# A change to a kernel

A Trainium2 kernel in raw Bass. Each change is traced through the code before it is run; then its result is given, and at the end why.

## The inputs

From the reference program:

~~~python
D_MODEL = 2048
BATCH = 1
SEQ = 256
DEPTH = 2
N_A_LAYERS = DEPTH // 2
N_B_LAYERS = DEPTH - N_A_LAYERS
RMS_EPS = 1e-6
L2_EPS = 1e-6
NEG_INF = -1e30
FORCE_SCORE = 1e4
GDN_QK_HEADS = 16
GDN_V_HEADS = 32
GDN_HEAD_DIM = 128
GDN_QK_DIM = GDN_QK_HEADS * GDN_HEAD_DIM
GDN_V_DIM = GDN_V_HEADS * GDN_HEAD_DIM
GDN_CONV_DIM = 2 * GDN_QK_DIM + GDN_V_DIM
GDN_CONV = 4
GDN_CHUNK = 64
GDN_IN_DIM = GDN_CONV_DIM + GDN_V_DIM + 2 * GDN_V_HEADS
NSA_HEADS = 16
NSA_KV_GROUPS = 4
NSA_HEADS_PER_GROUP = NSA_HEADS // NSA_KV_GROUPS
NSA_HEAD_DIM = 128
NSA_Q_DIM = NSA_HEADS * NSA_HEAD_DIM
NSA_IN_DIM = NSA_Q_DIM + 3 * NSA_HEADS
NSA_KV_DIM = 6 * NSA_KV_GROUPS * NSA_HEAD_DIM
CMP_BLOCK = 32
CMP_STRIDE = 16
CMP_HIDDEN = 256
SEL_BLOCK = 64
SEL_COUNT = 16
WINDOW = 512
Q_BLOCK = 128
SEL_RATIO = SEL_BLOCK // CMP_STRIDE
SEL_OVERLAP_W = (1.0, 2.0, 2.0, 2.0, 1.0)
FFN_HIDDEN = -(-8 * D_MODEL // (3 * 256)) * 256
kernel_name = "yoco_gdn_nsa_hybrid"
~~~

The reference program's inputs, by name, type and shape:

~~~text
x: float32 [1, 256, 2048]
mixer_norm_g: float32 [2, 2048]
ffn_norm_g: float32 [2, 2048]
ffn_w_gate_up: float32 [2, 2048, 11264]
ffn_w_down: float32 [2, 5632, 2048]
gdn_w_in: float32 [1, 2048, 12352]
gdn_conv_w: float32 [1, 4, 8192]
gdn_a_log: float32 [1, 32]
gdn_dt_bias: float32 [1, 32]
gdn_out_norm_g: float32 [1, 128]
gdn_w_out: float32 [1, 4096, 2048]
kv_norm_g: float32 [2048]
kv_w: float32 [2048, 3072]
cmp_pos: float32 [32, 128]
cmp_w1_k: float32 [4096, 256]
cmp_w2_k: float32 [256, 128]
cmp_w1_v: float32 [4096, 256]
cmp_w2_v: float32 [256, 128]
nsa_w_in: float32 [1, 2048, 2096]
nsa_w_out: float32 [1, 2048, 2048]
final_norm_g: float32 [2048]
~~~

## The kernel

This version passes the check below. Parts that the changes do not touch are left out, as marked.

~~~python
import concourse.bass as bass
from concourse import mybir
from contextlib import ExitStack
P = 128
SEQ, DM = 256, 2048
NT = SEQ // P
KT = DM // P
COLS = 512
CHK = 4
CHUNK = CHK * COLS
PIECE = CHUNK // 2
WS = 4
HEADS = 32
GROUPS = 8
# ... lines 15 to 23 left out
C_GDN = 16 * GROUPS
# ... lines 25 to 37 left out
MORE = 8 * (FBLK - 1)
RING = 6
O_FFN0 = 2 * B_FFN0
O_KV, O_CMP, O_ATT, O_FFN1 = [2 * b + MORE for b in (B_KV, B_CMP, B_ATT, B_FFN1)]
O_END = 2 * CHUNKS + 2 * MORE
def surplus(o):
    return MORE * ((o >= O_KV - 8) + (o >= O_END - 8))
K_ID, K_TRI, K_ONE = [P * i for i in range(3)]
K_EPS = 3 * P
K_NH = K_EPS + 1
K_EARLY = 3 * P + 16
K_CAP, K_STRT, K_M1, K_M1T, K_LV = [K_EARLY + P * i for i in range(5)]
K_I32 = K_LV + QUADS * 32
K_C1 = K_I32 + 32
K_D1 = K_C1 + 32
K_D0 = K_D1 + P
K_CD = K_D1 + 2 * P
K_CV = K_CD + NT * CB
K_SL = K_CV + NT * CB
K_END = K_SL + 16
A_CONV, A_GAIN = 0, GROUPS * 32
A_ALOG = A_GAIN + 5 * KT
A_DT = A_ALOG + HEADS
A_ONG = A_DT + HEADS
A_POS = A_ONG + 1
A_END = A_POS + CMPB
GW = 36
AW = 28
# ... lines 66 to 77 stand in the diff
            {16 + n + n // 2 * 2: ("z", n) for n in range(8)} | {18 + n + n // 2 * 2: ("out", n) for n in range(8)}
    slots, part, n = {}, None, 0
    for word in GDN_PIECES[it].split():
        if word.isdigit():
            slots[int(word)], n = (part, n), n + 1
        else:
            part, n = word.rstrip("0123456789"), int(word.lstrip("abcdefghijklmnopqrstuvwxyz") or 0)
    return slots
def gdn_accs():
# ... lines 87 to 93 stand in the diff
                turn = 1 - turn
            accs[it, part, n] = turn
    return accs
ACCS = gdn_accs()
def gdn_acc(it, part, n):
    return ACCS.get((it, part, n), 0) if isinstance(it, int) and it in GDN_PIECES else GDN_ACC.get(part, 0)
GDN_PAIR = {"gates1": 0, "gates1b": 0, "gates2": 0, "qk_t": 1, "ss": 1, "k_t": 0, "kkqk": 1, "v_t": 1, "v_t2": 1,
            "nw": 1, "ru": 0, "v0": 1, "s": 0, "ks": 1, "v1": 0, "o": 0, "o_t": 1}
for _lv in range(LEVELS):
    GDN_PAIR |= {f"y{_lv}": 0, f"t{_lv}": 1}
def gdn_table(which, text):
    return sorted([(int(hs), name, GDN_PAIR.get(name), which) for hs, *names in (line.split() for line in
                  text.strip().split("\n")) for name in names], key=lambda e: e[0])
SOLVE_STEPS = gdn_table(SOLVE, """
    0 y0
    1 t0
    2 u0 conv_v0a
    3 y1 conv_v0b
    4 t1
    5 u1 conv_v1a y2 strict conv_v1b
    7 silu_v t2 u2
    10 y3
    11 t3 u3
    13 y4
    14 t4
    15 u4 v_t2 y5
    16 t5 u5 nw
    18 ru
    19 v0
    20 s
    21 ks
    22 v1 fill
    23 o
    26 osum
# ... lines 128 to 149 stand in the diff
    7 dif
    9 qk_t conv_qk0a
    11 conv_qk0b conv_qk1a
    12 conv_qk1b
    16 silu_qk
    17 squares
    18 ss
    19 decay
    22 qkn
    23 v_t beta
    24 qk1
    25 kkqk
    28 k_t
    29 nr init masks""")
FIRST_STEPS = gdn_table(ONCE, """
    8 gates1
    10 gates1b
    13 gates2""") + gdn_table(PREP, """
    8 qk_t conv_qk0a conv_qk0b
    9 conv_qk1a
    11 conv_qk1b
    12 silu_qk
    14 squares
    17 ss fill factors qkn
    20 v_t dif k_t
    21 beta kkqk decay
    22 qk1 nr init
    23 masks""")
SOLVE_1 = gdn_table(SOLVE, """
    0 y0
    1 t0
    2 u0 conv_v0a
    3 y1 conv_v0b
    4 t1
    5 u1 conv_v1a y2 strict conv_v1b
    7 silu_v t2 u2
    10 y3
    11 t3 u3
# ... lines 188 to 192 left out
    19 v0
    21 s
    23 ks v1
    24 o fill osum
    27 oscale
    31 o_t""")
PREP_1 = gdn_table(PREP, """
    1 factors
    9 dif qk_t conv_qk0a
    11 conv_qk0b conv_qk1a
    13 conv_qk1b
    16 silu_qk
    17 squares decay
    18 ss
    21 qkn
    22 beta
    23 v_t
    25 qk1
    26 kkqk k_t
    28 nr init
    29 masks""")
SOLVE_7 = gdn_table(SOLVE, """
    0 y0
    1 t0
    2 u0 conv_v0a
    3 y1 conv_v0b
    4 t1
    5 u1 conv_v1a y2 strict conv_v1b
    7 silu_v t2 u2
    10 y3
    11 t3 u3
    13 y4
    14 t4
# ... lines 226 to 236 stand in the diff
    9 dif qk_t conv_qk0a
    11 conv_qk0b conv_qk1a
    15 conv_qk1b
    16 silu_qk squares
    18 decay ss
    21 qkn
    22 beta
    24 v_t qk1
    25 kkqk
    26 k_t nr init
    28 masks""")
# ... lines 248 to 254 stand in the diff
    return [(name, p, which) for h, name, p, which in table if h == hs]
def att_run(part, g, lo=0, hi=8):
    return [(part, g, n) for n in range(lo, hi)]
ATT_ORDER = [piece for part, g in (("q", 0), ("q", 1), ("q", 2), ("out", 0), ("q", 3), ("out", 1), ("out", 2), ("out", 3))
             for piece in att_run(part, g)]
ATT_COUNTS = (8, 12, 12, 12, 10, 10)
ATT_PIECES = [ATT_ORDER[sum(ATT_COUNTS[:it]):sum(ATT_COUNTS[:it + 1])] for it in range(len(ATT_COUNTS))]
ATT_BASE = [sum(len(p) for p in ATT_PIECES[:it]) for it in range(len(ATT_PIECES))]
ATT_PAIR = {"gates": 0, "gates_f": 0, "sc1a": 0, "sc0a": 1, "sc1b": 0, "sc0b": 1, "pt1a": 0, "pt0a": 1, "pva": 0,
            "ptc": 1, "pvc": 1, "pt1b": 0, "pt0b": 1, "pvb": 0, "o_t": 0, "q_t": 1}
def att_table(text):
    return [(int(at), name, ATT_PAIR.get(name)) for at, *names in (line.split() for line in text.strip().split("\n"))
            for name in names]
ATT_ONCE = att_table("""
    7 gates
    8 q_t gates_f""")
ATT_CHAIN_1 = att_table("""
    0 sc1a mx1a sc0a sc1b mx0a scc
    3 scs sc0b
    4 mx1b mx0b pt0a pt1a
    6 ptc
    7 pva
    8 pt1b pt0b
    9 pvc pvb
    12 o_t
    14 q_t""")
ATT_CHAIN_2 = att_table("""
# ... lines 282 to 311 left out
    15 q_t""")
ATT_CHAINS = {0: ATT_ONCE, 1: ATT_CHAIN_1, 2: ATT_CHAIN_2, 3: ATT_CHAIN_3, 4: ATT_CHAIN_4, KVG + 1: []}
def att_steps(it, at):
    return [(name, p, it if name == "q_t" or it == 0 else it - 1) for s, name, p in ATT_CHAINS[it]
            if s == at and not (name == "q_t" and it == KVG)]
class Phase:
    def __init__(self, start, lists, lo=0, hi=0, body=()):
        self.start, self.lo, self.hi = dict(start), lo, hi
        self.per = {k: sum(q == k for q, _ in body) for k in start}
        self.base, self.index = {}, {}
        n = dict(start)
        its = sorted([i for i in lists if i < lo]) + (["body"] if hi > lo else []) + sorted(i for i in lists if i >= hi)
        for i in its:
            self.base[i] = dict(n)
            seen = {k: 0 for k in n}
            self.index[i] = {}
            for pair, name in (body if i == "body" else lists[i]):
                self.index[i][name] = (pair, seen[pair])
                seen[pair] += 1
            times = hi - lo if i == "body" else 1
            n = {k: n[k] + times * seen[k] for k in n}
        self.end = n
    def before(self, name, it):
        key = it if isinstance(it, int) and it in self.base else "body"
        pair, at = self.index[key][name]
        value = self.base[key][pair] + at
        return value if key != "body" else (it - self.lo) * self.per[pair] + value
    def after(self, name, it):
# ... lines 340 to 346 stand in the diff
            uses.append((f"a{gdn_acc(it, part, n)}", f"{part}{n // 2}"))
        if part in ("qk", "v", "z") and n == 7:
            uses.append((f"a{gdn_acc(it, part, n)}", part))
        uses += [(f"x{p}", m) for m, p, _ in gdn_steps(key, hs) if p is not None]
    return uses
def ffn_uses(up, down):
    uses = [("a0", "gate"), ("a1", "up")] if up else []
    uses = [("a0", "m16"), ("a1", "m57")] if up and down else uses
    uses += [(f"a{k % 2}", f"down{k}") for k in range(4)] if down else []
    return uses + ([("x0", "hid_t")] if up else [])
def att_uses(it):
    uses, pieces = [], ATT_PIECES[it]
    for at in range(16):
        if at < len(pieces):
            part, g, n = pieces[at]
            if part == "q" and n == 7:
                uses.append((f"a{g % 2}", f"q{g}"))
            if part == "out" and n % 2:
                uses.append((f"a{n // 2 % 2}", f"out{g}{n // 2}"))
        uses += [(f"x{p}", f"{name}{g}") for name, p, g in att_steps(it, at) if p is not None]
    return uses
NORM_USES = [(f"x{r % 2}", f"norm{r}") for r in range(4)]
KV_TURNED = (0, 1, 2, 4)
KV_ORDER = ["k k k k", "k k k k", "k k c k c k c", "k c k k c k", "k c k c c k k", "k k k k"]
def kv_chunks():
    out, cmp_ = [], 0
    for s, kinds in enumerate(KV_ORDER):
        k = 0
        for kind in kinds.split():
            out.append(("kv", s, k) if kind == "k" else ("cmp", cmp_ // 4, cmp_ % 4))
            k, cmp_ = k + (kind == "k"), cmp_ + (kind == "c")
    return out
KV_CHUNKS = kv_chunks()
KV_AT = {chunk: i for i, chunk in enumerate(KV_CHUNKS)}
HID_AT, W2_AT = ("kv", 4, 3), ("kv", 5, 1)
BLOCKS0_HI, BLOCKS1_HI, HC_OUT = ("kv", 1, 2), ("kv", 3, 0), (("kv", 3, 1), ("kv", 4, 2))
BLOCKS_AT = ((("kv", 1, 1), ("kv", 1, 2), ("kv", 1, 3)), (("kv", 2, 2), ("kv", 2, 3), ("kv", 3, 0)))
# ... lines 384 to 390 stand in the diff
NORM2 = Phase(FFN0.end, {0: NORM_USES})
KV = Phase(NORM2.end, {0: KV_USES})
NORM3 = Phase(KV.end, {0: NORM_USES})
ATTN = Phase(NORM3.end, {it: att_uses(it) for it in range(KVG + 2)})
NORM4 = Phase(ATTN.end, {0: NORM_USES})
FFN1 = Phase(NORM4.end, {0: ffn_uses(True, False), 1: ffn_uses(True, True), FBLK - 1: ffn_uses(True, True),
                         FBLK: ffn_uses(False, True)}, 2, FBLK - 1, ffn_uses(True, True))
class Chain:
    def __init__(self, eng, semaphore):
        self.eng, self.sem, self.n, self.seen = eng, semaphore, 0, 0
    def link(self, instruction):
        instruction.then_inc(self.sem, 1)
        self.n, self.seen = self.n + 1, self.seen + 1
        self.eng.wait_ge(self.sem, self.n)
    def loop(self, lo, hi, per, body):
        base = self.n
        with self.eng.Fori(lo, hi) as it:
            self.n, self.seen = (it - lo) * per + base, 0
            body(it)
            assert self.seen == per, (self.seen, per)
        self.n = base + (hi - lo) * per
def build(nc, stream, consts, params, tails, w2, gfin, x, xt, out):
    f32, f32r = mybir.dt.float32, mybir.dt.float32r
    ALU, ACT, AX = mybir.AluOpType, mybir.ActivationFunctionType, mybir.AxisListType
    MUL, ADD, SUB = ALU.mult, ALU.add, ALU.subtract
    ds = bass.ds
    D_SC = float(P) ** -0.5
    ONE = dict(start=True, stop=True)
    ctx = ExitStack()
    rows_dram = nc.dram_tensor("gdn_rows", (GROUPS, 1024), f32, kind="Internal").ap()
# ... lines 421 to 426 left out
    with ctx:
# ... lines 428 to 430 left out
        A_HI, A_LO, B_HI, B_LO = (sb(n, [P, CHK * SEQ], f32r) for n in ("A_HI", "A_LO", "B_HI", "B_LO"))
# ... lines 432 to 437 left out
        GA, GP, CW, SM = sb("GA", [P, GROUPS * GW]), sb("GP", [P, GW]), sb("CW", [P, 32]), sb("SM", [P, 24])
# ... lines 439 to 485 left out
        BLOCKS = [((TR, UR), (NR, YQ)), ((A_HI, A_LO), (B_HI, B_LO))]
# ... lines 487 to 495 left out
        gfs = w(2 * 1024, DM)
        fin_junk, fin_parts = w(4 * 1024, NT * DM), SM[:, 8:16]
        (in_head, in_const, in_masks, sm_zero, x_first, tail_in, w2_in, fin_in, pad_zero, hi_ready, lo_ready, w_used, x_hi, sumsq, rstd, tail_hi, tail_lo,
         gate_abs, gate_exp, gate_ea, gate_ln, gate_g, gate_cum, gate_fac, rows_out, rows_in, conv_done, silu_done, sq_done, rb_done,
         qkn_done, qk1_done, cw_ready, gp_ready, dif_done, exp_done, n_ready, n_hi, n_strict, tu_fill, tu_ready, nc_done, nm_done, u_turned, u_ready, osq_done, osum_done,
         ors_done, o_scaled, act_hi, xp_done, xp_hi, xp_lo, mx_done, p_exp, sc_max, sc_exp, pc_ready,
         att_done, fin_mean, y_dve, y_act, out_done, dve_chain, pool_chain,
         t_done, m1_out, mix, silu_f, hid_done, z_step, z_hi, z_lo, act_lo, cmp_out, t0_done, h_t0) = (sem(n) for n in (
             "in_head in_const in_masks sm_zero x_first tail_in w2_in fin_in pad_zero hi_ready lo_ready w_used x_hi sumsq rstd tail_hi tail_lo "
             "gate_abs gate_exp gate_ea gate_ln gate_g gate_cum gate_fac rows_out rows_in conv_done silu_done sq_done rb_done "
             "qkn_done qk1_done cw_ready gp_ready dif_done exp_done n_ready n_hi n_strict tu_fill tu_ready nc_done nm_done u_turned u_ready osq_done osum_done "
             "ors_done o_scaled act_hi xp_done xp_hi xp_lo mx_done p_exp sc_max sc_exp pc_ready "
             "att_done fin_mean y_dve y_act out_done dve_chain pool_chain "
             "t_done m1_out mix silu_f hid_done z_step z_hi z_lo act_lo cmp_out t0_done h_t0").split())
        x_in = [sem(f"x_in{i}") for i in range(NT)]
        xt_in = [sem(f"xt_in{i}") for i in range(4)]
        raw_full = [sem(f"raw_full{i}") for i in range(RING)]
        acc_out = [sem(f"acc_out{i}") for i in range(2)]
        side_full = [sem(f"side_full{i}") for i in range(2)]
        c_out = [sem(f"c_out{i}") for i in range(NT)]
        side_out = [sem(f"side_out{i}") for i in range(2)]
        def wait_past(eng, semaphore, n):
            if not (isinstance(n, int) and n == 0):
                eng.wait_ge(semaphore, n)
        def gdn_c(it):
            counts = {n: len(gdn_slots(n)) for n in range(GROUPS + 2)}
            return sum(counts[n] for n in range(it)) if isinstance(it, int) else it * 32 + (counts[0] + counts[1] - 64)
        def gdn_pieces(it):
# ... lines 524 to 530 stand in the diff
            return {0: ob, FBLK: ob + 32 * FBLK - 40}[it] if isinstance(it, int) and it in (0, FBLK) else it * 32 + (ob - 16)
        def ffn_raw(base, it):
            return it * 24 + (2 * base - 8)
        def raw_at(base, it, wrap, kind, piece):
            if kind == "d" and wrap:
                tile, sem_, n = raw_piece(piece), raw_full[piece % RAWS], 4 * (FBLK - 1) + piece // RAWS + 1
                return tile, sem_, 16 * n + ffn_loads(base)
            s = piece % RING
            tile = RAW[:, s, :] if s < RAWS else raw_more[s - RAWS]
            n = it * 64 + (64 * (wrap - 1) + 16 * (piece // RING + 1))
            return tile, raw_full[s], n + (ffn_loads(base) if s < RAWS else 64 * (FBLK - 1) * (base == B_FFN1))
        def ffn_loads(base):
            return (2 * base + 16) * (16 // RAWS) - (32 * (FBLK - 1) if base == B_FFN1 else 0)
        def kv_done(*chunk):
            return O_KV + 2 * KV_AT[chunk] + 2
        def ffn_ahead(it, e):
            if e < 32:
                return FFN_OPS[e], 0
            last = isinstance(it, int) and it == FBLK - 1
            return (("d", e - 32, e - 32) if last else FFN_OPS[e - 32]), 1
        def att_act(g):
            return (TR, UR) if g % 2 else (A_HI, A_LO)
        def att_last(g):
            return O_ATT + 1 + [p for it in ATT_PIECES for p in it].index(("out", g, 7))
        def raw_piece(h):
            return RAW[:, h % RAWS, :]
        def products(pe, c, h, acc, hi, lo, first, last, base=0):
            pe.wait_ge(lo_ready, c + (h + 1))
# ... lines 559 to 583 left out
        def tail_tensor(pe, nth, n):
            wait_past(pe, side_out[0], n)
            pe.wait_ge(tail_lo, nth + 1)
            for kt in range(KT):
                both = (A_HI, A_LO)[kt // 8][:, kt % 8 * P:(kt % 8 + 1) * P]
# ... lines 589 to 621 left out
        def gdn_step_tensor(pe, name, p, g, it):
            if p is None:
                return
            wait_past(pe, side_out[p], GDN.before(name, it))
            dst = SIDE[p]
            kind, lv = name[0], int(name[1:]) if name[1:].isdigit() else None
            if name == "gates1":
                pe.wait_ge(in_const, 16)
                tail_tensor(pe, 0, GDN.before(name, it))
            elif name == "gates1b":
                tail_fold(pe, GDN.before(name, it), E)
# ... lines 633 to 642 left out
            elif name == "qk_t":
                pe.wait_ge(acc_out[gdn_acc(it, "qk", 7)], GDN.after("qk", it))
                turn(by_block(tokraw), p)
            elif name == "v_t":
                pe.wait_ge(acc_out[gdn_acc(it, "v", 7)], GDN.after("v", it))
# ... lines 648 to 698 left out
            elif name == "v0":
                gdn_done(pe, "ru", it)
                unit_products(p, UF, vb, 4)
            elif name == "s":
                gdn_done(pe, "v0", it)
# ... lines 704 to 706 left out
            elif name == "ks":
# ... lines 708 to 715 left out
            elif name == "v1":
                gdn_done(pe, "ks", it)
                unit_products(p, UF, vb[:, 512:1024], 4, 512)
            elif name == "o":
                gdn_done(pe, "v1", it)
# ... lines 721 to 726 left out
        def gdn_tensor(pe, it):
            c, pieces = gdn_c(it), gdn_pieces(it)
            first, last = (isinstance(it, int) and it == n for n in (0, GROUPS + 1))
            for hs in range(32):
                part, n, h = pieces.get(hs, (None, 0, 0))
                acc, k = gdn_acc(it, part, n), n // 2
                if part in ("out", "old"):
                    if n % 2 == 0:
                        pe.wait_ge(acc_out[acc], GDN.before(f"{part}{k}", it))
                    if n == 0 and isinstance(it, int) and it >= GROUPS:
                        gdn_done(pe, "o_t", it - 1)
                    products(pe, c, h, acc, *gdn_act(it - 2 if part == "out" else it - 3), True, True)
                    if n % 2 and k and last and part == "out":
                        norm_tensor(pe, NORM1, k - 1, (gdn_acc(it, part, n - 2), GDN.after(f"out{k - 1}", it)))
                elif part:
                    if n == 0:
                        wait_past(pe, acc_out[acc], GDN.before(part, it))
                    if n % 2 == 0 and first and part == "qk":
                        pe.wait_ge(x_first, k + 1)
                    products(pe, c, h, acc, X_HI, X_LO, k == 0, k == 3, 4 * k)
                for name, p, w_ in gdn_steps(it, hs):
                    gdn_step_tensor(pe, name, p, it - 1 if w_ == SOLVE else it, it)
            if last:
                norm_tensor(pe, NORM1, 3, (gdn_acc(it, "out", 7), GDN.after("out3", it)))
# ... lines 751 to 778 left out
        def last_products(pe, c):
            for t in range(NT):
                dst = ACC[1][:, t * COLS:(t + 1) * COLS]
                for h in (30, 31):
                    if t == 0:
                        pe.wait_ge(lo_ready, c + (h + 1))
                    for q in range(2):
                        at = (2 * (h % 2) + q) * SEQ + t * P
                        wh, wl = (b[:, h % WS, q * COLS:(q + 1) * COLS] for b in (W_HI, W_LO))
                        m = three(dst, B_HI[:, at:at + P], B_LO[:, at:at + P], wh, wl, h == 30 and q == 0, h == 31 and q == 1)
# ... lines 789 to 792 left out
        def ffn_tensor(pe, ph, ob, norm, it, nxt):
            c = ffn_c(ob, it)
            first = isinstance(it, int) and it == 0
            final_ = isinstance(it, int) and it == FBLK
# ... lines 797 to 803 left out
            for e in range(0 if first or final_ else 24):
# ... lines 805 to 811 left out
                if e == 1 and isinstance(it, int) and it == 1:
# ... lines 813 to 815 left out
            for k in range(0 if first else 4):
# ... lines 817 to 819 left out
                if k == (2 if isinstance(it, int) and it == FBLK - 1 else 3) and not final_:
# ... lines 821 to 825 left out
                for half in range(2):
                    products(pe, c, 24 + 2 * k + half, k % 2, *((B_HI, B_LO) if final_ else (A_HI, A_LO)), True, True)
# ... lines 828 to 978 left out
        def split_hi(act, c, h):
            if isinstance(c, int) and c + h >= O_END:
                return
            more = surplus(c + h) if isinstance(c, int) else 0
            act.wait_ge(raw_full[h % RAWS], (c - 2 * more if more else c) * (16 // RAWS) + 16 * (h // RAWS + 1))
            if not (isinstance(c, int) and c + h < WS):
# ... lines 985 to 1019 left out
        def act_in_scalar(act, p, n, used, gain=1.0, to=None):
            act.wait_ge(w_used, used)
            act.wait_ge(side_full[p], n)
            nc.scalar.activation((to or A_HI)[:, :], SIDE[p][:, :], ACT.Copy, scale=gain).then_inc(act_hi, 1)
        def pairs64(buf):
            return buf[:, :].rearrange("p (k two n) -> p k two n", two=2, n=64)
        def tail_scalar(act, nth, raw):
            act.wait_ge(tail_in, 16 * nth + 16)
            for half, buf in enumerate((A_HI, A_LO)):
                i = nc.scalar.activation(pairs64(buf)[:, :, 0, :], units(raw[:, half * 512:half * 512 + 512], 64), ACT.Copy)
            i.then_inc(tail_hi, 1)
        def gdn_step_scalar(act, name, p, g, it, used):
            n = GDN.after(name, it) if p is not None else None
# ... lines 1033 to 1070 left out
            elif name == "silu_v":
# ... lines 1072 to 1077 left out
            elif name == "fill":
                nc.scalar.activation(units(TR[:, :])[:, :, 1::2], every(K_ID)[:, :, 1::2], ACT.Copy).then_inc(tu_fill, 1)
            elif name == "qk1":
                act.wait_ge(qkn_done, g + 1)
                if not (isinstance(it, int) and it == 0):
                    gdn_done(act, "ks", it)
# ... lines 1084 to 1128 left out
                    i = nc.scalar.activation(band(TR[:, :], 2, 64)[:, :, 0:64], band(SIDE[p][:, :], 0, 64)[:, :, 0:64],
                                             ACT.Copy, scale=-1.0)
                i.then_inc(side_out[p], 1)
            elif kind == "u":
                act.wait_ge(u_turned, g * LEVELS + (lv + 1))
                if lv < QUADS - 1:
                    for r in range(4):
                        i = nc.scalar.activation(units(UQ[:, :], 32)[32 * r:32 * r + 32, :, :], quad(UF, r), ACT.Copy)
                elif lv == QUADS - 1:
                    nc.scalar.activation(UB[:, :].rearrange("p (u a n) -> p u a n", a=2, n=32), odd(units(UF)), ACT.Copy)
                    i = nc.scalar.activation(UR[:, :], UF, ACT.Copy)
                elif lv == QUADS:
                    for q in range(2):
                        i = nc.scalar.activation(quad(UR[:, :], 2 * q, 2 * q + 1), quad(UF, 2 * q, 2 * q + 1), ACT.Copy)
                else:
                    i = nc.scalar.activation(band(UR[:, :], 0, 64)[:, :, 64:P], band(UF, 0, 64)[:, :, 64:P], ACT.Copy)
                i.then_inc(u_ready, 1)
            elif name == "v0":
                take_out(act, p, n, VN[:, 0:512], SIDE[p][:, 0:512])
            elif name == "s":
                take_out(act, p, n, S, SIDE[p][:, 0:512])
            elif name == "v1":
                take_out(act, p, n, VN[:, 512:1024], SIDE[p][:, 0:512])
            elif name == "osum":
                gdn_done(act, "o", it)
                nc.scalar.activation(UF, ES, ACT.Square).then_inc(osq_done, 1)
            elif name == "o_t":
                act_in_scalar(act, p, n, used, ong_col, to=gdn_act(g)[0])
# ... lines 1157 to 1165 stand in the diff
                part, n, h = pieces.get(hs, (None, 0, 0))
                if first and hs == 4:
                    squares(act, 0, None, [junk, junk])
                    act.wait_ge(in_const, 16)
                    tail_scalar(act, 0, tailraw)
                if part in ("qk", "v", "z") and n == 7:
                    act.wait_ge(w_used, c + (h + 1))
                    if first:
                        act.wait_ge(rstd, 1)
                    if part == "z":
                        wait_past(act, o_scaled, LATE_Z if isinstance(it, int) and it == GROUPS else it)
                        stripe_out(gdn_acc(it, part, n), zs, rstd_c, ACT.Silu)
                    else:
                        stripe_out(gdn_acc(it, part, n), tokraw, rstd_c)
                if part == "out" and n % 2 and n > 1 and last:
                    norm_scalar(act, NORM1, 1, n // 2 - 1, 1)
                for name, p, w_ in gdn_steps(it, hs):
                    gdn_step_scalar(act, name, p, it - 1 if w_ == SOLVE else it, it, a_free)
                if held is not None:
                    split_hi(act, c, held)
                held = h + WS if part and hs in HI_HELD and not first and not last else None
                if part and held is None:
                    split_hi(act, c, h + WS)
            if last:
                norm_scalar(act, NORM1, 1, 3, 1)
                squares(act, 1, GDN.end, [junk, junk])
        def stripe_squares(act, ph, k):
            act.wait_ge(acc_out[k % 2], ph.after(f"down{k}", FBLK))
# ... lines 1194 to 1216 left out
        def ffn_scalar(act, ph, base, ob, it, nrm, nxt):
            c = ffn_c(ob, it)
            first, last, final_ = (isinstance(it, int) and it == n for n in (0, FBLK - 1, FBLK))
# ... lines 1220 to 1236 left out
            for e in range(0 if first or final_ else 24):
# ... lines 1238 to 1241 left out
                if e == 1 and isinstance(it, int) and it == 1:
                    take_out(act, 0, ph.after("hid_t", 0), hid_t)
                    act.wait_ge(side_out[0], ph.after("hid_t", 0))
                    nc.scalar.activation(A_HI[:, :], hid_t, ACT.Copy).then_inc(act_hi, 1)
            for k in range(0 if first else 4):
# ... lines 1247 to 1250 left out
                if k == (2 if last else 3) and not final_:
                    take_out(act, 0, ph.after("hid_t", it), hid_t)
                    if last:
                        act.wait_ge(side_out[0], ph.after("hid_t", it))
                        nc.scalar.activation(B_HI[:, :], hid_t, ACT.Copy).then_inc(act_hi, 1)
# ... lines 1256 to 1267 left out
            if not final_:
                act.wait_ge(w_used, c + 32)
                act.wait_ge(side_out[0], ph.after("hid_t", it))
                nc.scalar.activation(A_HI[:, :], hid_t, ACT.Copy).then_inc(act_hi, 1)
# ... lines 1272 to 1377 left out
        def split_lo(dve, c, h):
            if isinstance(c, int) and c + h >= O_END:
# ... lines 1380 to 1403 left out
        def act_in_vector(dve, p, nth, gain=None, to=None):
            dve.wait_ge(act_hi, nth)
            to_hi, to_lo = to or (A_HI, A_LO)
# ... lines 1407 to 1412 left out
        def tail_vector(dve, nth, raw):
            dve.wait_ge(tail_hi, nth + 1)
            for half, buf in enumerate((A_HI, A_LO)):
# ... lines 1416 to 1472 left out
        def gdn_step_vector(dve, link, name, p, g, it):
            n = GDN.after(name, it) if p is not None else None
# ... lines 1475 to 1534 left out
            elif name == "strict":
# ... lines 1536 to 1544 left out
            elif kind == "u":
# ... lines 1546 to 1549 left out
                for r, c in {4: ((1, 0), (3, 2)), 5: ((2, 0), (2, 1), (3, 0), (3, 1))}.get(lv, ()):
# ... lines 1551 to 1560 left out
            elif name == "ks":
# ... lines 1562 to 1572 left out
            elif name == "osum":
# ... lines 1574 to 1576 left out
            elif name == "oscale":
                if isinstance(it, int) and it == GROUPS:
                    dve.wait_ge(acc_out[gdn_acc(it, "z", 7)], GDN.after("z", it))
# ... lines 1580 to 1584 left out
        def gdn_vector(dve, link, it):
            c, pieces = gdn_c(it), gdn_pieces(it)
            first, last = (isinstance(it, int) and it == n for n in (0, GROUPS + 1))
            held = None
            for hs in range(32):
                part, n, h = pieces.get(hs, (None, 0, 0))
                if first and hs == 5:
                    dve.wait_ge(in_const, 16)
                    tail_vector(dve, 0, tailraw)
                if part in ("out", "old") and n % 2:
                    add_to_h(dve, c + (h + 1), gdn_acc(it, part, n), n // 2)
                    if part == "out" and n > 1 and last:
                        norm_vector(dve, NORM1, 1, n // 2 - 1, 1)
                for name, p, w_ in gdn_steps(it, hs):
                    gdn_step_vector(dve, link, name, p, it - 1 if w_ == SOLVE else it, it)
                if held is not None:
                    split_lo(dve, c, held)
                held = h + WS if part and hs in LO_HELD and not first and not last else None
                if part and held is None:
                    split_lo(dve, c, h + WS)
            if last:
                norm_vector(dve, NORM1, 1, 3, 1)
        def ffn_lo(dve, ph, base, ob, it, e):
# ... lines 1608 to 1613 left out
            else:
                src = {"13": t13, "24": t24}.get(kind, raw)
# ... lines 1616 to 1661 left out
        def ffn_vector(dve, ph, base, ob, norm, it, hi0, nxt, link=None):
            c = ffn_c(ob, it)
            first, final_ = (isinstance(it, int) and it == n for n in (0, FBLK))
# ... lines 1665 to 1688 left out
            for e in range(0 if first or final_ else 24):
                if e == 20:
                    hid_lo(it, A_HI, A_LO)
# ... lines 1692 to 1704 left out
            for k in range(0 if first else 4):
# ... lines 1706 to 1726 left out
                if k == 2 and isinstance(it, int) and it == FBLK - 1:
                    hid_lo(FBLK, B_HI, B_LO)
# ... lines 1729 to 1805 left out
        def att_step_vector(dve, link, name, p, g, it):
# ... lines 1807 to 1863 left out
            elif name == "o_t":
                act_in_vector(dve, p, g + (GROUPS + FBLK + 1), to=att_act(g))
# ... lines 1866 to 1890 left out
        def _(sp):
# ... lines 1892 to 1914 left out
            def feed(first, end, more=0):
                with sp.Fori(2 * first // RAWS, 2 * end // RAWS) as i:
# ... lines 1917 to 1919 left out
            def feed_ffn(base, ob):
# ... lines 1921 to 1926 left out
                for p in range(24):
                    next_piece(1, p, p - RAWS + 1 if p < RAWS else free[p])
                with sp.Fori(2, FBLK) as it:
                    for p in range(24):
                        next_piece(it, p, free[p])
                for p in range(8):
                    sp.wait_ge(lo_ready, ffn_c(ob, FBLK) + 24 + (free[p] if p < RAWS else p - RAWS + 1))
                    load_piece(base + C_FFN - 4 + p // 2, p)
            feed(RAWS, B_FFN0 + 8)
            feed_ffn(B_FFN0, O_FFN0)
            feed(B_KV, B_KV + 8, MORE)
            sp.wait_ge(w_used, O_KV)
            sp.wait_ge(sumsq, 6)
            sp.dma_start(w2s, w2).then_inc(w2_in, 16)
            sp.dma_start(tailraw2, tails[:, KT * 64:]).then_inc(tail_in, 16)
            feed(B_KV + 8, B_FFN1 + 8, MORE)
            feed_ffn(B_FFN1, O_FFN1)
            sp.dma_start(gfs, gfin).then_inc(fin_in, 16)
            for t, half, by_act, by_dve in ((0, 0, 2, 0), (0, 1, 0, 2), (1, 0, 0, 3), (1, 1, 3, 4)):
                cols = slice(half * 1024, (half + 1) * 1024)
                if by_act:
                    sp.wait_ge(y_act, by_act)
                if by_dve:
                    sp.wait_ge(y_dve, by_dve)
                sp.dma_start(out[t * P:(t + 1) * P, cols], hn[:, t, cols]).then_inc(out_done, 16)
            sp.wait_ge(out_done, 16 * 4)
        @block.tensor
        def _(pe):
# ... lines 1955 to 1962 stand in the diff
            ffn_tensor(pe, FFN0, O_FFN0, NORM1, 0, None)
            pe.wait_ge(z_lo, 2)
            ffn_tensor(pe, FFN0, O_FFN0, NORM1, 1, None)
            with pe.Fori(2, FBLK - 1) as it:
                ffn_tensor(pe, FFN0, O_FFN0, NORM1, it, None)
            ffn_tensor(pe, FFN0, O_FFN0, NORM1, FBLK - 1, None)
            ffn_tensor(pe, FFN0, O_FFN0, NORM1, FBLK, NORM2)
            kv_tensor(pe)
            for it in range(KVG + 2):
                att_tensor(pe, it)
            ffn_tensor(pe, FFN1, O_FFN1, NORM4, 0, None)
            pe.wait_ge(z_lo, 4)
            ffn_tensor(pe, FFN1, O_FFN1, NORM4, 1, None)
            with pe.Fori(2, FBLK - 1) as it:
                ffn_tensor(pe, FFN1, O_FFN1, NORM4, it, None)
            ffn_tensor(pe, FFN1, O_FFN1, NORM4, FBLK - 1, None)
            ffn_tensor(pe, FFN1, O_FFN1, NORM4, FBLK, None)
        @block.scalar
        def _(act):
            act.wait_ge(sm_zero, 1)
            nc.scalar.activation(SM[:, 23:24], SM[:, 22:23], ACT.Copy)
            act.wait_ge(in_head, 16)
            for r in range(4):
                first_scalar(act, r)
                split_hi(act, 0, r)
# ... lines 1988 to 1995 stand in the diff
            ffn_scalar(act, FFN0, B_FFN0, O_FFN0, 0, 2, None)
            ffn_scalar(act, FFN0, B_FFN0, O_FFN0, 1, 2, None)
            with act.Fori(2, FBLK - 1) as it:
                ffn_scalar(act, FFN0, B_FFN0, O_FFN0, it, 2, None)
            ffn_scalar(act, FFN0, B_FFN0, O_FFN0, FBLK - 1, 2, None)
            ffn_scalar(act, FFN0, B_FFN0, O_FFN0, FBLK, 2, (NORM2, 2, 2))
            kv_scalar(act)
            tail_scalar(act, 1, tailraw2)
            for it in range(KVG + 2):
                att_scalar(act, it)
            ffn_scalar(act, FFN1, B_FFN1, O_FFN1, 0, 4, None)
            ffn_scalar(act, FFN1, B_FFN1, O_FFN1, 1, 4, None)
            with act.Fori(2, FBLK - 1) as it:
                ffn_scalar(act, FFN1, B_FFN1, O_FFN1, it, 4, None)
            ffn_scalar(act, FFN1, B_FFN1, O_FFN1, FBLK - 1, 4, None)
            ffn_scalar(act, FFN1, B_FFN1, O_FFN1, FBLK, 4, None)
        @block.vector
        def _(dve):
            chain = Chain(dve, dve_chain)
            dve.memset(SM[:, :], 0.0).then_inc(sm_zero, 1)
            dve.memset(cin[:, :, 0:3], 0.0)
            dve.memset(YQ[:, :].bitcast(f32), 0.0).then_inc(pad_zero, 1)
            dve.wait_ge(pad_zero, 1)
            dve.wait_ge(sm_zero, 1)
            dve.wait_ge(in_head, 16)
            for r in range(4):
                first_vector(dve, r)
# ... lines 2023 to 2029 stand in the diff
            ffn_vector(dve, FFN0, B_FFN0, O_FFN0, NORM1, 0, GROUPS, None)
            ffn_vector(dve, FFN0, B_FFN0, O_FFN0, NORM1, 1, GROUPS, None)
            with dve.Fori(2, FBLK - 1) as it:
                ffn_vector(dve, FFN0, B_FFN0, O_FFN0, NORM1, it, GROUPS, None)
            ffn_vector(dve, FFN0, B_FFN0, O_FFN0, NORM1, FBLK - 1, GROUPS, None)
            ffn_vector(dve, FFN0, B_FFN0, O_FFN0, NORM1, FBLK, GROUPS, (NORM2, 2, 2))
            kv_vector(dve)
            tail_vector(dve, 1, tailraw2)
            for it in range(KVG + 2):
                att_vector(dve, chain.link, it)
            done = GROUPS + FBLK + KVG
            ffn_vector(dve, FFN1, B_FFN1, O_FFN1, NORM4, 0, done, None)
            ffn_vector(dve, FFN1, B_FFN1, O_FFN1, NORM4, 1, done, None)
            with dve.Fori(2, FBLK - 1) as it:
                ffn_vector(dve, FFN1, B_FFN1, O_FFN1, NORM4, it, done, None)
            ffn_vector(dve, FFN1, B_FFN1, O_FFN1, NORM4, FBLK - 1, done, None)
            ffn_vector(dve, FFN1, B_FFN1, O_FFN1, NORM4, FBLK, done, None, chain.link)
        @block.gpsimd
        def _(pool):
            chain = Chain(pool, pool_chain)
            pool.wait_ge(in_const, 16)
            rstd_pool(pool, chain.link, 0)
            with pool.Fori(1, GROUPS + 1) as it:
                gdn_pool(pool, it)
            for nth in range(1, 4):
                rstd_pool(pool, chain.link, nth)
            for t in range(NT):
# ... lines 2057 to 2059 left out
def constants():
# ... lines 2061 to 2077 left out
    for t in range(NT):
        tok = (t * P + i)[:, None]
        key = np.arange((t + 1) * P)[None]
        if t == NT - 1:
            K[:, K_D1:K_D1 + 2 * P] = np.where(key <= tok, tok - key, FAR)
# ... lines 2083 to 2090 left out
def layout(inputs):
# ... lines 2092 to 2106 left out
    for it in range(GROUPS + 2):
        slots = gdn_slots(it)
        for part, n in (slots[hs] for hs in sorted(slots) if slots[hs][1] % 2 == 0):
            kts = [2 * n]
            if part == "qk":
# ... lines 2112 to 2115 left out
            elif part == "z":
                put(chunked(win, kts, 4 * QK + COLS * min(it, GROUPS - 1)))
# ... lines 2118 to 2141 left out
    for part, g, n in (piece for it in ATT_PIECES for piece in it if piece[2] % 2 == 0):
# ... lines 2143 to 2147 left out
    for g in range(GROUPS):
# ... lines 2149 to 2181 left out
~~~

## The check

Each version is built for the chip and then run in the instruction-level simulator with its race detector on. The run must end, and the outputs must be finite and agree with the reference within bounds. A version can fail by a data race, a semaphore race, a deadlock, NaN or inf, wrong values, a read of memory that it has not written, or a refusal by the build. The simulator fills memory that was never written with NaN and refuses most reads of bytes that still belong to an earlier tile.

## Change 1, to the kernel above

~~~diff
--- before.py
+++ after.py
@@ -66,12 +66,15 @@
 PREP, SOLVE, OUT, ONCE = "prep", "solve", "out", "once"
 GDN_ACC = {"qk": 1, "v": 0, "z": 1}
 LATE_Z = GROUPS - 1
+EDGE = LATE_Z - 1
+OWN = (0, 1, EDGE, LATE_Z, GROUPS, GROUPS + 1)
 PIECES_0 = "qk 0 1 2 3 4 6 7 8 v 9 10 11 12 13 14 15 16 z 17 18 20 21 23 25 27 29"
 PIECES_1 = "qk 0 1 2 3 4 5 6 7 v 8 9 10 11 12 13 14 15 z 16 18 20 22 25 28 29 30"
-PIECES_7 = "qk 0 1 2 3 4 5 6 7 v 8 9 10 11 12 13 14 16 out 18 20 25 30"
-PIECES_8 = "old4 0 1 2 3 z 4 5 6 8 9 10 11 12 out 13 14 15 16 18 19 20 26"
+PIECES_6 = "qk 0 1 2 3 4 5 6 7 v 8 9 10 11 12 13 14 15 z 16 17 21 23 24 26 28 30 out 19 20"
+PIECES_7 = "qk 0 1 2 3 4 5 6 7 v 8 9 10 11 12 13 14 15 old2 16 18 20 22 23 25 out 27 30"
+PIECES_8 = "old2 0 1 2 3 4 5 z 6 7 8 9 10 11 12 13 out 14 15 16 17 18 19 20 26"
 PIECES_9 = "out 0 1 2 3 4 5 6 7"
-GDN_PIECES = {0: PIECES_0, 1: PIECES_1, LATE_Z: PIECES_7, GROUPS: PIECES_8, GROUPS + 1: PIECES_9}
+GDN_PIECES = {0: PIECES_0, 1: PIECES_1, EDGE: PIECES_6, LATE_Z: PIECES_7, GROUPS: PIECES_8, GROUPS + 1: PIECES_9}
 def gdn_slots(it):
     if it not in GDN_PIECES:
         return {n: ("qk", n) for n in range(8)} | {8 + n: ("v", n) for n in range(8)} | \
@@ -87,7 +90,7 @@
     accs, turn = {}, 0
     for it in sorted(GDN_PIECES):
         slots = gdn_slots(it)
-        if it == LATE_Z:
+        if it == EDGE:
             turn = 0
         for part, n in (slots[hs] for hs in sorted(slots)):
             if n == 0 or (part in ("out", "old") and n % 2 == 0):
@@ -128,22 +131,26 @@
     27 oscale
     31 o_t""")
 LAST_STEPS = gdn_table(SOLVE, """
-    0 y0 t0 u0 conv_v0a
-    2 y1 t1 u1 conv_v0b
-    3 y2 strict
-    4 t2 u2 conv_v1a
+    0 y0
+    1 t0 u0 conv_v0a
+    2 y1 conv_v0b
+    3 t1 u1
+    4 y2 strict conv_v1a
+    5 t2 u2 conv_v1b
     6 y3
-    7 t3 u3 conv_v1b silu_v
+    7 t3 u3 silu_v
     8 y4
     9 t4 u4
     10 v_t2 y5
     11 t5
     12 u5 nw
     13 ru
-    14 v0 s
-    15 ks
-    16 v1 o
-    18 osum oscale
+    14 v0
+    15 s
+    16 ks
+    17 v1
+    18 o osum
+    19 oscale
     20 o_t""")
 PREP_STEPS = gdn_table(PREP, """
     1 factors
@@ -226,11 +233,12 @@
     15 u4 v_t2 y5
     16 t5 u5 nw
     18 ru
-    19 v0
-    21 s ks
-    23 v1 fill o
-    24 osum
-    25 oscale
+    20 v0
+    21 s
+    22 ks
+    23 v1 fill
+    25 o osum
+    26 oscale
     30 o_t""")
 PREP_7 = gdn_table(PREP, """
     1 factors
@@ -248,7 +256,7 @@
 HI_HELD = ()
 LO_HELD = (1, 2, 4, 6, 14)
 def gdn_steps(it, hs):
-    table = {0: FIRST_STEPS, 1: SOLVE_1 + PREP_1, LATE_Z: SOLVE_7 + PREP_7, GROUPS: LAST_STEPS,
+    table = {0: FIRST_STEPS, 1: SOLVE_1 + PREP_1, EDGE: SOLVE_STEPS + PREP_STEPS, LATE_Z: SOLVE_7 + PREP_7, GROUPS: LAST_STEPS,
              GROUPS + 1: []}.get(it) if isinstance(it, int) else None
     if table is None:
         table = SOLVE_STEPS + PREP_STEPS
@@ -340,7 +348,7 @@
         return self.before(name, it) + 1
 def gdn_uses(it):
     uses, slots = [], gdn_slots(it)
-    key = it if it in (0, 1, LATE_Z, GROUPS, GROUPS + 1) else None
+    key = it if it in OWN else None
     for hs in range(32):
         part, n = slots.get(hs, (None, 0))
         if part in ("out", "old") and n % 2:
@@ -384,7 +392,7 @@
 KV_USES = [(f"a{_k % 2}", f"kv{_k}") for _k in range(6)] + \
     [("x0", "kv_t0"), ("x0", "kv_t2"), ("x0", "hid_t"), ("x0", "kv_t4"), ("x1", "kv_t1"), ("x1", "w2")]
 ZERO = {"a0": 0, "a1": 0, "x0": 0, "x1": 0}
-GDN = Phase(ZERO, {i: gdn_uses(i) for i in (0, 1, LATE_Z, GROUPS, GROUPS + 1)}, 2, LATE_Z, gdn_uses(2))
+GDN = Phase(ZERO, {i: gdn_uses(i) for i in OWN}, 2, EDGE, gdn_uses(2))
 NORM1 = Phase(GDN.end, {0: NORM_USES})
 FFN0 = Phase(NORM1.end, {0: ffn_uses(True, False), 1: ffn_uses(True, True), FBLK - 1: ffn_uses(True, True),
                          FBLK: ffn_uses(False, True)}, 2, FBLK - 1, ffn_uses(True, True))
@@ -524,7 +532,7 @@
             slots = gdn_slots(it if isinstance(it, int) else 2)
             return {hs: (*slots[hs], h) for h, hs in enumerate(sorted(slots))}
         def gdn_act(g):
-            return (B_HI, B_LO) if isinstance(g, int) and g == GROUPS - 2 else (A_HI, A_LO)
+            return (B_HI, B_LO) if isinstance(g, int) and g in (EDGE - 1, LATE_Z) else (A_HI, A_LO)
         def gdn_done(eng, name, it):
             eng.wait_ge(side_out[GDN_PAIR[name]], GDN.after(name, it))
         def ffn_c(ob, it):
@@ -1157,9 +1165,9 @@
         def gdn_scalar(act, it):
             c, pieces = gdn_c(it), gdn_pieces(it)
             first, last = (isinstance(it, int) and it == n for n in (0, GROUPS + 1))
-            a_part = "old" if isinstance(it, int) and it == GROUPS else "out"
+            a_part = "old" if isinstance(it, int) and it in (LATE_Z, GROUPS) else "out"
             a_free = c + max([h + 1 for part, n, h in pieces.values() if part == a_part] or [16])
-            if isinstance(it, int) and it == LATE_Z:
+            if isinstance(it, int) and it == EDGE:
                 a_free = c
             held = None
             for hs in range(32):
@@ -1955,8 +1963,9 @@
             gdn_tensor(pe, 0)
             pe.wait_ge(pad_zero, 1)
             gdn_tensor(pe, 1)
-            with pe.Fori(2, LATE_Z) as it:
+            with pe.Fori(2, EDGE) as it:
                 gdn_tensor(pe, it)
+            gdn_tensor(pe, EDGE)
             gdn_tensor(pe, LATE_Z)
             gdn_tensor(pe, GROUPS)
             gdn_tensor(pe, GROUPS + 1)
@@ -1988,8 +1997,9 @@
             gdn_scalar(act, 0)
             act.wait_ge(pad_zero, 1)
             gdn_scalar(act, 1)
-            with act.Fori(2, LATE_Z) as it:
+            with act.Fori(2, EDGE) as it:
                 gdn_scalar(act, it)
+            gdn_scalar(act, EDGE)
             gdn_scalar(act, LATE_Z)
             gdn_scalar(act, GROUPS)
             gdn_scalar(act, GROUPS + 1)
@@ -2023,7 +2033,8 @@
                 split_lo(dve, 0, r)
             gdn_vector(dve, chain.link, 0)
             gdn_vector(dve, chain.link, 1)
-            chain.loop(2, LATE_Z, 13, lambda it: gdn_vector(dve, chain.link, it))
+            chain.loop(2, EDGE, 13, lambda it: gdn_vector(dve, chain.link, it))
+            gdn_vector(dve, chain.link, EDGE)
             gdn_vector(dve, chain.link, LATE_Z)
             gdn_vector(dve, chain.link, GROUPS)
             gdn_vector(dve, chain.link, GROUPS + 1)
~~~

### Trace

1. The diff in its order.
 - Constants: `EDGE = 6`, `OWN = (0, 1, 6, 7, 8, 9)`. New `PIECES_6`, changed `PIECES_7` and `PIECES_8` alter which weight piece runs in which slot.
 - `gdn_accs`: the reset of `turn` moves from trip 7 to trip 6. Touches PSUM `ACC[0]`, `ACC[1]`.
 - `LAST_STEPS` and `SOLVE_7`: side steps move to later slots.
 - `gdn_steps`: trip 6 gets the body tables as its own entry.
 - `gdn_uses` and `GDN = Phase(...)`: own lists for `OWN`, body 2 to 5. Touches the expected values of `acc_out` and `side_out`.
 - `gdn_act`: B buffers for groups 5 and 7.
 - `gdn_scalar`: `a_part` is "old" for trips 7 and 8, `a_free = c` for trip 6.
 - Tensor, scalar and vector blocks: loops end at 6, and trip 6 is issued separately.

2. Piece totals. Old trips: 24 + 24 + 5·32 + 20 + 20 + 8 = 256. New trips: 24 + 24 + 4·32 + 26 + 24 + 22 + 8 = 256. `gdn_c(6)` is 48 + 128 = 176, and the loop formula 32·it − 16 gives 176 at it = 6. The stream offsets after the phase stay put, and the loader's total is unchanged.

3. Which activation feeds each output piece? Trip 6 `out` 0 and 1 use group 4. Trip 7 `old2` gives n = 2..7 with it − 3 = 4, which completes group 4, and its `out` 0, 1 use group 5. Trip 8 `old2` completes group 5 and `out` covers group 6. Trip 9 covers group 7. Every group has eight pieces.

4. Activation buffers. Group 5 is written by `o_t` in trip 6 into B, while group 4 in A is still read through trip 7's `old` pieces. Group 6 goes to A in trip 7, and `a_free` is then c + the last `old` piece (h = 22), so it waits for the last read of group 4. Group 7 goes to B in trip 8, with `a_free` past `old` (h = 6), the last read of group 5. These assignments are consistent.

5. The body trips. `gdn_slots(2)` is unchanged, and its accumulators come from `GDN_ACC`: qk 1, v 0, z 1, out 0. Only the trip count drops from 5 to 4. The vector chain's 13 links per trip are unaffected, since the body's steps are the same.

6. Accumulators of trip 6, by hand. `turn` starts at 0. qk n = 0 flips it to 1, v n = 0 to 0, z n = 0 (slot 16) to 1. Slot 17 is z n = 1, still 1. Slot 19 is `out` n = 0: "`if n == 0 or (part in ("out", "old") and n % 2 == 0): turn = 1 - turn`" flips to 0. Slot 20 keeps 0. Slot 21 is z n = 2, which does not flip, and `accs[it, part, n] = turn` stores 0. So `ACCS[6,"z",0..1]` = 1 and `ACCS[6,"z",2..7]` = 0. In every other own list an accumulating part runs without an `out` or `old` piece inside it, so this interleaving is new to `gdn_accs`.

7. Does something else place the z part in one accumulator? `gdn_acc` returns `ACCS.get(...)` for an integer trip in `GDN_PIECES`, and 6 is one. `gdn_tensor` takes `acc = gdn_acc(it, part, n)` per piece. No line corrects it. The z stripe of group 6 is split over two accumulators.

8. What does the first z piece wait for? "`if n == 0: wait_past(pe, acc_out[acc], GDN.before(part, it))`". Here `acc` is that of n = 0, so the semaphore is `acc_out[1]`. The value comes from `Phase`, where z is registered by its n = 7 entry: "`uses.append((f"a{gdn_acc(it, part, n)}", part))`", that is `a0`. Value and semaphore belong to different accumulators.

9. The numbers. Trip 0: qk 1, v 0, z 1, so a0 = 1, a1 = 2. Trip 1, with `turn` carried at 1: qk 0, v 1, z 0, so a0 = 3, a1 = 3. Each body trip adds v and out0..out3 to a0 (5), and qk and z to a1 (2). After four trips: a0 = 23, a1 = 11. In trip 6 the a0 uses are v (0), out0 (1), z (2). So `GDN.before("z", 6)` = 23 + 2 = 25.

10. Can `acc_out[1]` reach 25 there? By slot 16 of trip 6 only qk of that trip adds to it, giving 12. Further drains of `ACC[1]` belong to trip 7 and later, and each needs the tensor engine to issue its products first. The tensor stream is at slot 16 of trip 6 and goes no further. The body of `stripe_out` is left out; the `Phase` bookkeeping that passes in the other trips counts one increment per use, and doubling it would break those waits. The wait is for 25 against 12.

11. Does the stop spread? Scalar at z n = 7 waits `w_used` c + (h + 1), which never comes; the vector engine at slot 20 waits on `w_used` c + 20 in `add_to_h`; the loader waits for slots to free. Nothing can raise `acc_out[1]`.

12. Behind the wait another fault lies: z n = 2 writes `ACC[0]` with no wait, after `out` 0 and 1, while `add_to_h` reads it, and with k = 1 it accumulates onto that output. The split of piece h = 20 is issued at h = 16 on the vector engine, before that read, so `lo_ready` does not order it. The Trainium skill's PSUM page says that a TensorE write against a VectorE read in one bank and quadrant collides. This place is never reached.

13. The step tables of trips 7 and 8 come after the stop and cannot be met first. Earlier trips keep their waits, because bases up to trip 5 do not change.

14. Weighing: the unreachable value 25 on `acc_out[1]` holds on every schedule and comes before the overwrite and the wrong sum. The forecast is a hang of the tensor engine in trip 6 at slot 16, with the other engines waiting behind it.

Verdict before the run: it deadlocks (chance of passing: 3 in 100).

### Result

The version deadlocked.

~~~text
DeadlockException: Deadlock detected!
simulate(): machine quiescent with 13 timeline(s) still parked — deadlock:
  Core 0: PE waits for ACT, ACT waits for PE.
  The program has branches, so an instruction said to be still to come may never run.
  Core 0: PE is stuck at I-2940 (EventSemaphore, just before kernel.py:572): acc_out1 (Sem190) is 12 and must be >= 25. ACT I-10605 (Activation, kernel.py:1000) would add 1, but comes 96 instructions after I-10470, where ACT is stuck; 45 more instructions would add to it.
  Core 0: ACT is stuck at I-10470 (Activation, kernel.py:1137): side_full1 (Sem192) is 86 and must be >= 87. PE I-2963 (Matmult, kernel.p
~~~

## Trying a fix

Steps 6 to 10 found it. PE's `acc_out1` at 12, needing 25, is the first z piece of trip 6: semaphore from z 0, value from z 7 on a0. z must keep z 0's accumulator past `out` 0, making the wait 11 + 1 = 12.

~~~diff
--- before.py
+++ after.py
@@ -96,5 +96,5 @@
             if n == 0 or (part in ("out", "old") and n % 2 == 0):
                 turn = 1 - turn
-            accs[it, part, n] = turn
+            accs[it, part, n] = turn if n == 0 or part in ("out", "old") else accs[it, part, n - 1]
     return accs
 ACCS = gdn_accs()
~~~

All z pieces of trip 6 now use accumulator 1 and `out` 0 and 1 use 0, as in the body, so z neither waits for 25 nor adds onto the output. Later trips keep their turns. The remaining risk lies behind the old stop: the moved steps of trips 7 and 8, such as `o` now after `qk1`, and group 7 in the B buffers, rest partly on left-out lines. Chance of passing: 77 in 100.

The patched version failed with a data race.

~~~text
RaceCondition: Single-core race (core 0)
READ(W_LO) without proper synchronization with prior op WRITE(W_LO) which is DVE instruction #855, but this READ is only synchronized with DVE instructions through #854.
Prior Instruction I-13544 : DVE TensorTensor wait:S[hi_ready]>=205 out=[dt.float32r@W_LO_set:[[4096, 128], [1, 1024]]] in=[dt.float32@RAW_set:[[4096, 128], [1, 1024]], dt.float32@W_HI_set:[[4096, 128], [1, 1024]]] op=AluOpType.subtract  update:S[lo_ready]++1
Current Instruction I-3175 :  PE Matmult out=[dt.float32@ACC1_set:[[1024, 128], [1, 512]]] in=[dt.float32r@W_LO_set:[[4096, 128], [1, 512]], dt.float32r@X_HI_set:[[4096, 128], [1, 128]]] start_tensor_calc=False stop_tensor_calc=False tile_size=(128, 128) tile_position=(0, 0) 
~~~

### A second try, on top of the first

The first deadlock is gone; a second fault behind it shows. `split_lo` waits for `hi_ready` at `c + h + 1`, so 205 is piece 204, split in trip 6 as 176 + 28. Products take the `W_LO` slot from `h % WS`, and the splits likely do too: 28 gives slot 0. Trip 7 starts at 202, because trip 6 has 26 pieces, and PE reads its h = 0, piece 202, from slot 0 after `lo_ready` 203, while 204 lands there. The counts 20, 24 and 32 were multiples of `WS`; the change's 26 and 22 are not, and `raw_full` values suffer likewise. `c` must be a multiple of `WS` with the remainder in `h`. `gdn_c` and `gdn_pieces` feed all three engines: trip 7 becomes 200 + 2, trip 8 224 + 2, trip 9 248.

~~~diff
--- before.py
+++ after.py
@@ -528,8 +528,9 @@
         def gdn_c(it):
             counts = {n: len(gdn_slots(n)) for n in range(GROUPS + 2)}
-            return sum(counts[n] for n in range(it)) if isinstance(it, int) else it * 32 + (counts[0] + counts[1] - 64)
+            return sum(counts[n] for n in range(it)) // WS * WS if isinstance(it, int) else it * 32 + (counts[0] + counts[1] - 64)
         def gdn_pieces(it):
             slots = gdn_slots(it if isinstance(it, int) else 2)
-            return {hs: (*slots[hs], h) for h, hs in enumerate(sorted(slots))}
+            skew = sum(len(gdn_slots(n)) for n in range(it)) % WS if isinstance(it, int) else 0
+            return {hs: (*slots[hs], h) for h, hs in enumerate(sorted(slots), skew)}
         def gdn_act(g):
             return (B_HI, B_LO) if isinstance(g, int) and g in (EDGE - 1, LATE_Z) else (A_HI, A_LO)
~~~

Every `c + h` keeps its value, so the semaphore counts stay, while `h % WS` and the raw slots now agree across trips 6 to 9. The skew of 2 is even, so the halves of each chunk keep their parity. Body trips and trips 0, 1, 6 and 9 have skew 0. The risk is a third fault in trips 7 and 8, where steps moved and buffers changed, or a left-out line that takes `h` otherwise. Chance of passing: 74 in 100.

The patched version passed the check.

The run confirms the alignment together with the first try's accumulator rule; nothing was run on a chip. The patch cures both faults and gives up nothing of the change. Three points were guesses at left-out lines: that `products` takes its slot from `h % WS`, printed only in `last_products`; that `split_lo` waits for `hi_ready` at `c + h + 1`, of which the message shows only the value 205; and that the raced read was piece 202. The slot of the splits is likewise not printed. "so the semaphore counts stay" is false for `raw_full`, whose wait values change in trips 7 and 8.

## Why change 1 failed

Two rules decide. First, a stripe has one accumulator: its entry wait goes by the first piece and its use is registered by the last. `gdn_accs` deals accumulators by a toggle, which an even `out` piece flips. Before the change no `out` or `old` piece stood inside an accumulating part of an own list, and the body takes its accumulators from `GDN_ACC`.

Second, a piece's buffer slot must follow from its place in the whole stream. The code takes slots from the index within a trip, so each trip must start at a multiple of `WS`, or its index must begin at the remainder, as in the patch. Every trip's piece count used to be a multiple of 4, and the starts with them. The new lengths of trips 6 and 8 broke this, while their sum with trip 7 kept the phase total.

On a chip. The first fault would hang it too, since the semaphore cannot reach the value; not run.

The trace in hindsight. The forecast of the hang was right, by the real cause: steps 6, 8, 9 and 10 decide it.

The trace missed the second fault. Step 2 lists 26 and 22 and compares only totals and the loop formula, not the start of each trip with the number of slots. Steps 12 and 13 look behind the stop and do not name it either.

Step 4 is wrong in "the last `old` piece (h = 22)" and "(h = 6)": those pieces have h = 21 and h = 5; 22 and 6 are h + 1.

Step 11 is wrong in "Scalar at z n = 7 waits": ACT stops earlier, on `side_full1` at 86 of 87, likely for `t5` in slot 16, which PE issues after the z piece. Its stop for the vector engine at slot 20 is likely too late as well: in slot 16 that engine has `u5` and the `split_lo` of piece h = 20, and ACT issues the matching `split_hi` only after the `t5` step at which it is stuck.

Step 1 is wrong in "side steps move to later slots" for one step: in `LAST_STEPS` `conv_v1b` moves from slot 7 to slot 5. The verdict does not rest on it.

Step 10 leaned on the left-out `stripe_out`; the count of 12 settles that doubt. Step 12's overwrite of `ACC[0]` was never reached. The patched version lacks it, since its z stays in `ACC[1]` throughout.

To carry over. When pieces of another part are interleaved into an accumulating part, and accumulators are dealt out by a toggle, list the accumulator of each piece from first to last, and check that the entry wait and the use registered at the last piece name the same one. When slots go by an index within a trip, check also that each trip starts at a multiple of the number of slots, or that its index begins at the remainder; an unchanged total does not show it.
